# A change to a kernel

A Trainium2 kernel in raw Bass. Each change is traced through the code before it is run; then its result is given, and at the end why.

## The inputs

From the reference program:

~~~python
D_MODEL = 1024
BATCH = 1
SEQ = 512
DEPTH = 1
DEC_BATCH = 8
DEC_SEQ = 16
PAST_LEN = 128
CHUNK = 64
N_HEADS = 8
HEAD_DIM = 64
V_DIM = 2 * HEAD_DIM
QK_WIDTH = N_HEADS * 2 * HEAD_DIM
ATTN_WIDTH = N_HEADS * V_DIM
ATTN_SCALE = HEAD_DIM ** -0.5
Q_BLOCK = 128
C_CONV = D_MODEL
CONV_K = 31
SPLITS = [QK_WIDTH, 2 * QK_WIDTH, 2 * QK_WIDTH + ATTN_WIDTH, 2 * QK_WIDTH + ATTN_WIDTH + 2 * C_CONV]
W_IN_COLS = SPLITS[-1] + 2 * D_MODEL
PEER_HEADS = 8
N_KEYS = 128
N_EXPERTS = N_KEYS * N_KEYS
PEER_TOPK = 16
D_KEY = 256
D_KEY_HALF = D_KEY // 2
PEER_BLOCK = 128
EPS = 1e-6
NEG_INF = -1e30
kernel_name = "chunk_causal_diffattn_conformer_peer"
_drawn_inputs = setup_inputs
def setup_inputs(seed: int = 0) -> dict:
    key = jax.random.key(seed)
    ks = jax.random.split(key, 32)
    f32 = jnp.float32
    def nrm(k, shape, scale):
        return jax.random.normal(k, shape, f32) * scale
    L = DEPTH
    return {
        "x_prompt": nrm(ks[0], (BATCH, SEQ, D_MODEL), 1.0),
        "x_sample": nrm(ks[1], (DEC_BATCH, DEC_SEQ, D_MODEL), 1.0),
        "cache_k": nrm(ks[2], (L, DEC_BATCH, PAST_LEN, N_HEADS, 2, HEAD_DIM), 1.0),
        "cache_v": nrm(ks[3], (L, DEC_BATCH, PAST_LEN, N_HEADS, V_DIM), 1.0),
        "cache_conv": nrm(ks[4], (L, DEC_BATCH, CONV_K - 1, C_CONV), 1.0),
        "g_mix": 1.0 + nrm(ks[5], (L, D_MODEL), 0.02),
        "w_in": nrm(ks[6], (L, D_MODEL, W_IN_COLS), D_MODEL ** -0.5),
        "b_gate": nrm(ks[7], (L, 2 * D_MODEL), 0.01),
        "g_qn": 1.0 + nrm(ks[8], (L, HEAD_DIM), 0.02),
        "g_kn": 1.0 + nrm(ks[9], (L, HEAD_DIM), 0.02),
        "lam_q1": nrm(ks[10], (L, HEAD_DIM), 0.1),
        "lam_k1": nrm(ks[11], (L, HEAD_DIM), 0.1),
        "lam_q2": nrm(ks[12], (L, HEAD_DIM), 0.1),
        "lam_k2": nrm(ks[13], (L, HEAD_DIM), 0.1),
        "g_sub": 1.0 + nrm(ks[14], (L, V_DIM), 0.02),
        "w_attn_out": nrm(ks[15], (L, ATTN_WIDTH, D_MODEL), ATTN_WIDTH ** -0.5),
        "w_dw": nrm(ks[16], (L, CONV_K, 1, C_CONV), CONV_K ** -0.5),
        "b_dw": nrm(ks[17], (L, C_CONV), 0.01),
        "g_cln": 1.0 + nrm(ks[18], (L, C_CONV), 0.02),
        "b_cln": nrm(ks[19], (L, C_CONV), 0.01),
        "w_conv_out": nrm(ks[20], (L, C_CONV, D_MODEL), C_CONV ** -0.5),
        "w_out": nrm(ks[21], (L, D_MODEL, D_MODEL), D_MODEL ** -0.5),
        "g_ffn": 1.0 + nrm(ks[22], (L, D_MODEL), 0.02),
        "w_pq": nrm(ks[23], (L, D_MODEL, PEER_HEADS * D_KEY), D_MODEL ** -0.5),
        "sub_keys": nrm(ks[24], (L, PEER_HEADS, 2, N_KEYS, D_KEY_HALF), D_KEY_HALF ** -0.5),
        "expert_u": nrm(ks[25], (L, N_EXPERTS, D_MODEL), D_MODEL ** -0.5),
        "expert_v": nrm(ks[26], (L, N_EXPERTS, D_MODEL), PEER_HEADS ** -0.5),
    }
def setup_inputs(seed=0):
    import zlib
    import numpy as np
    out = dict(_drawn_inputs(seed))
    spreads = {}
    factors = {'b_gate': 6.527,
     'g_qn': 3.113,
     'lam_q1': 132.067,
     'g_sub': 37.352,
     'b_dw': 3.855,
     'g_cln': 43.871,
     'b_cln': 83.431,
     'lam_q2': 28.728,
     'g_ffn': 16.35,
     'lam_k2': 8.0}
    for name, (base, spread) in spreads.items():
        noise = np.random.default_rng([zlib.crc32(name.encode()), seed]).standard_normal(out[name].shape)
        drawn = base * np.exp(spread * noise) if base else spread * noise
        out[name] = __import__('jax').numpy.asarray(drawn.astype(out[name].dtype))
    for name, factor in factors.items():
        out[name] = (out[name] * factor).astype(out[name].dtype)
    return out
~~~

## The kernel

This version passes the check below. Parts that the changes do not touch are left out, as marked.

~~~python
import math
from contextlib import ExitStack
import concourse.bass as bass
from concourse import mybir
ALU = mybir.AluOpType
ACT = mybir.ActivationFunctionType
AX_X = mybir.AxisListType.X
F32 = mybir.dt.float32
U32 = mybir.dt.uint32
P = 128
D = 1024
DT = D // P
PROMPT = 512
TOK = 640
TILES = TOK // P
PT = PROMPT // P
CHUNK = 64
HEADS = 8
DH = 64
STREAMS = 8
NEW = 16
PAST = 128
# ... lines 23 to 26 left out
SCALE = DH ** -0.5
# ... lines 28 to 35 left out
U_LEN = HIST + PROMPT + STREAMS * (HIST + NEW)
US = HIST + PROMPT
C_GMIX, C_BGATE, C_BDW, C_GCLN, C_BCLN, C_GFFN, C_GSUB = 0, 8, 24, 32, 40, 48, 56
C_M, C_NM, C_SEL, C_DW = 57, 58, 59, 59 + 2 * HEADS - 1
# ... lines 40 to 42 left out
class Chain:
    def __init__(self, eng, sem):
        self.eng, self.sem, self.n = eng, sem, 0
    def did(self, instruction):
        self.n += 1
        instruction.then_inc(self.sem, 1)
    def settled(self):
        self.eng.wait_ge(self.sem, self.n)
    def restart(self):
        self.settled()
        self.eng.sem_clear(self.sem)
        self.n = 0
class Memory:
    def __init__(self, nc, ctx):
        def sb(name, shape, dt=F32):
            return ctx.enter_context(nc.sbuf_tensor(name, shape, dt))
        slab_a = sb("slab_a", [P, DT * TOK])
        slab_d = sb("slab_d", [P, DT * TOK])
        slab_e = sb("slab_e", [P, DT * TOK])
# ... lines 62 to 68 stand in the diff
        self.ident = sb("ident", [P, P])
        self.ones = sb("ones", [P, P])
        self.lam = sb("lam", [P, 16])
        self.small = sb("small", [P, 64])
        self.psum = ctx.enter_context(nc.psum_tensor("psum", [P, 8, 512], F32))
        channels = lambda s: s[:, :].rearrange("p (c t) -> p c t", c=DT)
        tiles = lambda s: s[:, :].rearrange("p (i n) -> p i n", i=TILES)
        self.xnT, self.h = channels(slab_a), tiles(slab_a)
        self.v, self.mT = tiles(slab_d), channels(slab_d)
        self.oT, self.xn2 = channels(slab_e), tiles(slab_e)
        self.qkT = slab_qk[:, :].rearrange("p (g t) -> p g t", g=2 * HEADS)
        self.scores = slab_qk[:, :].rearrange("p (n k) -> p n k", k=2 * NKEYS)
# ... lines 81 to 83 left out
        self.acc_s = self.work[:, 7168:8192].rearrange("p (c n q) -> p c n q", c=DT, n=STREAMS)
        self.wk = [slab_w[:, s * DT * WCH:(s + 1) * DT * WCH].rearrange("p (c n) -> p c n", c=DT) for s in range(2)]
        self.wu = [slab_w[:, s * D:(s + 1) * D].rearrange("p (c n) -> p c n", c=DT) for s in range(8)]
        self.wo = [slab_w[:, s * 4 * D:(s + 1) * 4 * D].rearrange("p (c n) -> p c n", c=DT) for s in range(2)]
        self.w_dw = cols[:, C_DW:C_DW + DT * TAPS].rearrange("p (c k) -> p c k", c=DT)
    def col(self, c, j=0):
        return self.cols[:, bass.ds(c + j, 1)]
def by_channels(w, c0, n):
    return w.rearrange("(c p) n -> p c n", p=P)[:, :, bass.ds(c0, n)]
def columns_of(t):
    return t[:, 0:PROMPT], t[:, PROMPT:TOK]
# ... lines 95 to 97 left out
def project(nc, ctx, m, xT, w_in, cols_d, rows_d, ident_d, cc_T, k_p, k_s, v_p, v_s, c_p, c_s):
# ... lines 99 to 112 left out
    work, psum, xnT, uT, wk = m.work, m.psum, m.xnT, m.uT, m.wk
# ... lines 114 to 118 left out
    acc = work[:, 5120:5120 + PROMPT]
    product = work[:, 5632:5632 + D].rearrange("p (c n q) -> p c n q", c=DT, n=STREAMS)
    sg = [work[:, 3840 + s * TOK:3840 + (s + 1) * TOK] for s in range(2)]
    zsum, zvar, zstd, zr = [m.small[:, 4 * k:4 * k + 4] for k in range(4)]
# ... lines 123 to 128 left out
    def _(sp):
        sp.dma_start(m.cols[:, :], cols_d).then_inc(consts_in, 16)
        sp.dma_start(m.rows[:, :], rows_d).then_inc(consts_in, 16)
        sp.dma_start(m.ident[:, :], ident_d).then_inc(consts_in, 16)
# ... lines 133 to 137 left out
        for j in range(DT):
            sp.dma_start(uT[:, j, US:].rearrange("p (b t) -> p b t", b=STREAMS)[:, :, 0:HIST],
                         cc_T[j]).then_inc(hist_in, 16)
        with sp.Fori(1, DT // 2) as c:
# ... lines 142 to 149 left out
        with sp.Fori(1, NCH // 2) as c:
# ... lines 151 to 154 left out
    def _(pool):
# ... lines 156 to 160 left out
        for j in range(DT):
            pool.dma_start(c_p[j], uT[:, j, US - HIST:US]).then_inc(c_stored, 16)
            pool.dma_start(c_s[j], uT[:, j, US:].rearrange("p (b t) -> p b t", b=STREAMS)[:, :, NEW:]).then_inc(c_stored, 16)
        streams = uT[:, :, US:].rearrange("p c (n t) -> p c n t", n=STREAMS)
        for k in range(TAPS):
            w = m.w_dw[:, :, k:k + 1, None].to_broadcast([P, DT, STREAMS, NEW])
            if k == 0:
                nc.gpsimd.tensor_tensor(m.acc_s, streams[:, :, :, 0:NEW], w, ALU.mult).then_inc(s_tap, 1)
            else:
                nc.gpsimd.tensor_tensor(product, streams[:, :, :, k:k + NEW], w, ALU.mult).then_inc(s_tap, 1)
# ... lines 171 to 174 left out
        pool.dma_start(v_p.rearrange("(i p) n -> p i n", p=P), m.v[:, 0:PT, :]).then_inc(v_stored, 16)
        pool.dma_start(v_s, m.v[:, PT, :]).then_inc(v_stored, 16)
# ... lines 177 to 181 left out
    def _(pe):
# ... lines 183 to 195 left out
        def turn(c, n, first):
# ... lines 197 to 199 left out
            for g in range(2):
                last = nc.tensor.transpose(psum[:, 5 + n % 2, g * P:(g + 1) * P], zq[n % 2][:, g * P:(g + 1) * P],
                                           m.ident[:, :])
            last.then_inc(zT_ps, 1)
        def qk_body(c, first):
            for n in range(2 * TILES):
                s, i = divmod(n, TILES)
# ... lines 207 to 214 left out
        def glu_body(c, first):
            for s in range(2):
# ... lines 217 to 219 left out
                for part in range(2):
                    for k in range(DT):
                        w = wk[s][:, k, part * P:(part + 1) * P]
                        nc.tensor.matmul(psum[:, glu[s][part], :], w, xnT[:, k, 0:PROMPT],
                                         start=(k == 0), stop=(k == DT - 1))
                        last = nc.tensor.matmul(psum[:, glu[s][2], part * P:(part + 1) * P], w, xnT[:, k, PROMPT:TOK],
# ... lines 226 to 228 left out
        with pe.Fori(1, DT // 2) as c:
# ... lines 230 to 232 left out
        with pe.Fori(1, QK // 2) as c:
            qk_body(c, False)
        with pe.Fori(QK // 2, NCH // 2) as c:
            for n in range(2 * TILES):
                s, i = divmod(n, TILES)
# ... lines 238 to 242 left out
    def _(act):
# ... lines 244 to 250 left out
        def gates(c, s, first):
# ... lines 252 to 254 left out
            nc.scalar.activation(sg[s][:, 0:PROMPT], psum[:, glu[s][1], :], ACT.Sigmoid)
            nc.scalar.activation(sg[s][:, PROMPT:TOK], psum[:, glu[s][2], P:2 * P], ACT.Sigmoid).then_inc(gate_ready, 1)
        for s in range(2):
            gates(0, s, True)
        with act.Fori(1, DT // 2) as c:
            for s in range(2):
                gates(c, s, False)
        def conv_out(j):
            act.wait_ge(tap, TAPS * j + TAPS)
            nc.scalar.activation(m.yT[:, bass.ds(j, 1), 0:PROMPT].rearrange("p a t -> p (a t)"), acc, ACT.Identity,
                                 bias=m.col(C_BDW, j)).then_inc(acc_free, 1)
        def turned(c, n):
            s, i = divmod(n, TILES)
            act.wait_ge(zT_ps, 2 * TILES * c + (n + 1))
            nc.scalar.activation(m.qkT[:, bass.ds(4 * c + 2 * s, 2), i * P:(i + 1) * P],
                                 psum[:, 5 + n % 2, 0:WCH].rearrange("p (g t) -> p g t", g=2), ACT.Copy).then_inc(zT_free, 1)
        def store(c, n):
            s, i = divmod(n, TILES)
            act.wait_ge(z_ready, 2 * TILES * c + (n + 1))
            col = bass.ds(2 * WCH * c + (s * WCH - D), WCH)
            dst = k_p[i * P:(i + 1) * P, col] if i < PT else k_s[:, col]
            act.dma_start(dst, zq[n % 2]).then_inc(k_stored[n % 2], 16)
        for kind in range(2):
            with act.Fori(kind * QK // 4, (kind + 1) * QK // 4) as c:
# ... lines 279 to 295 left out
    def _(dve):
        steps = Chain(dve, dve_did)
        dve.wait_ge(consts_in, 48)
        lam = m.lam
        for k in range(2):
            a = m.rows[:, R_LAM + 2 * k * DH:R_LAM + (2 * k + 1) * DH]
            b = m.rows[:, R_LAM + (2 * k + 1) * DH:R_LAM + (2 * k + 2) * DH]
            steps.did(nc.vector.tensor_tensor(zg[:, k * DH:(k + 1) * DH], a, b, ALU.mult))
        steps.settled()
        steps.did(nc.vector.tensor_reduce(lam[:, 0:2], zg[:, 0:2 * DH].rearrange("p (k d) -> p k d", k=2), AX_X, ALU.add))
        steps.settled()
        dve.wait_ge(sq_used, DT)
        for (a, b) in zip(columns_of(rB), (psum[:, 0, :], psum[:, 1, 0:P])):
            nc.vector.tensor_scalar(a, b, 1.0 / D, EPS, ALU.mult, ALU.add).then_inc(var_ready, 1)
        dve.wait_ge(std_ready, 1)
        steps.did(nc.vector.reciprocal(rB, std))
        steps.settled()
        for c in range(DT):
            nc.vector.scalar_tensor_tensor(xnT[:, c, :], xnT[:, c, :], m.col(C_GMIX + c), rB, ALU.mult, ALU.mult).then_inc(xnT_ready, 1)
        with dve.Fori(0, DT // 2) as c:
            for s in range(2):
                dve.wait_ge(gate_ready, 2 * c + (s + 1))
                nc.vector.tensor_tensor(uT[:, bass.ds(2 * c + s, 1), HIST:US].rearrange("p a t -> p (a t)"),
                                        psum[:, glu[s][0], :], sg[s][:, 0:PROMPT], ALU.mult)
                streams = uT[:, bass.ds(2 * c + s, 1), US:].rearrange("p a (b t) -> p (a b) t", b=STREAMS)[:, :, HIST:]
                nc.vector.tensor_tensor(streams, psum[:, glu[s][2], 0:P].rearrange("p (b t) -> p b t", b=STREAMS),
                                        sg[s][:, PROMPT:TOK].rearrange("p (b t) -> p b t", b=STREAMS),
                                        ALU.mult).then_inc(u_ready, 1)
        dve.wait_ge(hist_zero, 1)
        def taps(c, n):
            for k in range(n * TAPS // (2 * TILES), (n + 1) * TAPS // (2 * TILES)):
                w = m.w_dw[:, bass.ds(c, 1), k:k + 1].rearrange("p a k -> p (a k)")
                u = uT[:, bass.ds(c, 1), k:k + PROMPT].rearrange("p a t -> p (a t)")
                if k == 0:
                    dve.wait_ge(acc_free, c + 1)
                    nc.vector.tensor_scalar(acc, u, w, None, ALU.mult).then_inc(tap, 1)
                else:
                    dve.wait_ge(tap, TAPS * c + k)
                    nc.vector.scalar_tensor_tensor(acc, u, w, acc, ALU.mult, ALU.add).then_inc(tap, 1)
        for kind in range(2):
            gain = m.rows[:, R_GQ + kind * DH:R_GQ + (kind + 1) * DH]
            steps.restart()
            with dve.Fori(kind * QK // 4, (kind + 1) * QK // 4) as c:
                for n in range(2 * TILES):
                    i = n % TILES
                    dve.wait_ge(z_sq, 2 * TILES * c + (n + 1))
                    steps.did(nc.vector.tensor_reduce(zsum, groups(zs[n % 2]), AX_X, ALU.add))
                    steps.settled()
                    nc.vector.tensor_scalar(zvar, zsum, 1.0 / DH, EPS, ALU.mult, ALU.add).then_inc(z_var, 1)
                    steps.did(nc.vector.tensor_tensor(groups(zg), groups(psum[:, i, 0:WCH]),
                                                      gain[:, None, :].to_broadcast([P, 4, DH]), ALU.mult))
                    dve.wait_ge(z_std, 2 * TILES * c + (n + 1))
                    steps.did(nc.vector.reciprocal(zr, zstd))
# ... lines 349 to 353 left out
                    nc.vector.tensor_tensor(groups(zq[n % 2]), groups(zg),
                                            zr[:, :, None].to_broadcast([P, 4, DH]), ALU.mult).then_inc(z_ready, 1)
                    taps(c, n)
                steps.restart()
        with dve.Fori(QK // 2, NCH // 2) as c:
            for n in range(2 * TILES):
                s, i = divmod(n, TILES)
                dve.wait_ge(z_ps, 2 * TILES * c + (n + 1))
                nc.vector.tensor_copy(m.v[:, i, bass.ds(2 * WCH * c + (s * WCH - 2 * D), WCH)],
                                      psum[:, i, 0:WCH]).then_inc(z_ready, 1)
def attend(nc, ctx, m, ck_T, cv, v_s):
# ... lines 365 to 367 left out
    laid = sem("laid")
    bd_zero, bd_ready, lam_exp, lam_ready = sem("bd_zero"), sem("bd_ready"), sem("lam_exp"), sem("lam_ready")
    names = ("logits", "max_ready", "exp_ready", "probs", "probsT_ps", "probsT", "out_ps", "out_done")
    s_ps, s_max, s_exp, s_prob, s_pT, s_pTs, s_out, s_done = [sem("s_" + n) for n in names]
    p_ps, p_max, p_exp, p_prob, p_pT, p_pTs, p_out, p_done = [sem("p_" + n) for n in names]
    masked, head_ready = sem("masked"), sem("head_ready")
    tap, acc_free = sem("tap"), sem("acc_free2")
    dve_did = sem("dve_did2")
    work, psum, slab_w, small = m.work, m.psum, m.slab_w, m.small
    T = PAST + NEW
    UNIT = HEADS // 2
# ... lines 379 to 387 stand in the diff
    diffT = [work[:, 3584 + s * 512:4096 + s * 512] for s in range(2)]
    acc = work[:, 4608:4608 + PROMPT]
    sp_probs = [work[:, 5248 + s * T:5248 + (s + 1) * T] for s in range(2)]
    bd = [work[:, 5536 + s * 256:5792 + s * 256] for s in range(2)]
    kn = [work[:, 6048 + s * P:6176 + s * P].rearrange("p (h q) -> p h q", h=HEADS) for s in range(2)]
    sprobsT = [work[:, 6304 + s * 256:6560 + s * 256] for s in range(2)]
    mx = [small[:, 16 + 4 * s:18 + 4 * s] for s in range(2)]
    nmx = [small[:, 24 + 4 * s:26 + 4 * s] for s in range(2)]
    den = [small[:, 32 + 4 * s:34 + 4 * s] for s in range(2)]
# ... lines 397 to 402 stand in the diff
    def _(sp):
        def load(s, b):
            sp.dma_start(slab_w[:, s * 3072:s * 3072 + 1024], ck_T[bass.ds(b, 1)].rearrange("a p n -> (a p) n")).then_inc(cache_in[s], 16)
            sp.dma_start(slab_w[:, s * 3072 + 1024:s * 3072 + 2048], cv[bass.ds(b, 1)].rearrange("a p n -> (a p) n")).then_inc(cache_in[s], 16)
            sp.dma_start(slab_w[0:NEW, s * 3072 + 2048:s * 3072 + 3072], v_s[bass.ds(b * NEW, NEW), :]).then_inc(cache_in[s], 16)
        for s in range(2):
            load(s, s)
        with sp.Fori(1, STREAMS // 2) as c:
            for s in range(2):
                sp.wait_ge(s_out, LU * c + (2 * s - 2))
                load(s, 2 * c + s)
    @block.gpsimd
    def _(pool):
        nc.gpsimd.memset(acc, 0.0).then_inc(acc_free, 1)
        for s in range(2):
            nc.gpsimd.memset(bd[s], 0.0).then_inc(bd_zero, 1)
        pool.wait_ge(bd_zero, 2)
        def lay(s, b):
            new = bass.ds(b * NEW + PROMPT, NEW)
            for k in range(2):
                rows = slice(k * DH, (k + 1) * DH)
# ... lines 424 to 493 stand in the diff
            if i == 0:
                pe.wait_ge(head_ready, 2 * c + (s + 1))
            if u >= 2:
                pe.wait_ge(p_exp, U * c + (u - 1))
            for j in range(2):
                rows = slice(j * DH, (j + 1) * DH)
                last = nc.tensor.matmul(psum[:, 2 * (u % 2) + j, 0:n], qh[s][rows, i * P:(i + 1) * P], kh[s][rows, 0:n],
                                        start=True, stop=True)
            last.then_inc(p_ps, 1)
        def turn(c, u):
            i = u % PT
            pe.wait_ge(p_prob, U * c + (u + 1))
            if u >= 2:
                pe.wait_ge(p_pTs, U * c + (u - 1))
            for k in range(i + 1):
                last = nc.tensor.transpose(psum[:, 4 + u % 2, k * P:(k + 1) * P], diff[u % 2][:, k * P:(k + 1) * P], m.ident[:, :])
            last.then_inc(p_pT, 1)
# ... lines 511 to 531 stand in the diff
        def stream_exp(c, u):
# ... lines 533 to 559 stand in the diff
            if u >= 2:
                act.wait_ge(p_prob, U * c + (u - 1))
            for j in range(2):
                last = nc.scalar.activation(probs[u % 2][:, j, 0:n], psum[:, 2 * (u % 2) + j, 0:n], ACT.Exp,
                                            bias=nmx[u % 2][:, j:j + 1], scale=SCALE, accum_out=den[u % 2][:, j:j + 1])
            last.then_inc(p_exp, 1)
        def copy(c, u):
            n = (u % PT + 1) * P
            act.wait_ge(p_pT, U * c + (u + 1))
# ... lines 569 to 578 stand in the diff
        def conv_out(c):
            act.wait_ge(tap, TAPS * c + TAPS)
            nc.scalar.activation(m.yT[:, bass.ds(c + DT // 2, 1), 0:PROMPT].rearrange("p a t -> p (a t)"), acc, ACT.Identity,
                                 bias=m.col(C_BDW, c + DT // 2)).then_inc(acc_free, 1)
# ... lines 583 to 596 stand in the diff
        steps = Chain(dve, dve_did)
        lam = m.lam
        dve.wait_ge(lam_exp, 1)
        steps.did(nc.vector.tensor_scalar(lam[:, 6:7], lam[:, 3:4], -LAMBDA_INIT, None, ALU.add))
        steps.settled()
        steps.did(nc.vector.tensor_tensor(minus_lam, lam[:, 6:7], lam[:, 2:3], ALU.subtract))
        steps.settled()
        steps.did(nc.vector.scalar_tensor_tensor(row_sign, m.col(C_M), minus_lam, m.col(C_NM), ALU.mult, ALU.add))
# ... lines 605 to 628 stand in the diff
            dve.wait_ge(p_ps, U * c + (u + 1))
            nc.vector.memset(psum[0:CHUNK, b:b + 2, n - CHUNK:n], NEG).then_inc(masked, 1)
            dve.wait_ge(masked, U * c + (u + 1))
            steps.did(nc.vector.reduce_max(mx[u % 2], psum[:, b:b + 2, 0:n], AX_X))
            steps.settled()
            nc.vector.tensor_scalar(nmx[u % 2], mx[u % 2], -SCALE, None, ALU.mult).then_inc(p_max, 1)
        def combine(c, u):
            n = (u % PT + 1) * P
            dve.wait_ge(p_exp, U * c + (u + 1))
            steps.did(nc.vector.reciprocal(rden[u % 2], den[u % 2]))
            steps.settled()
            steps.did(nc.vector.tensor_scalar(second[:, 0:n], probs[u % 2][:, 1, 0:n], rden[u % 2][:, 1:2], minus_lam,
                                              ALU.mult, ALU.mult))
            steps.settled()
            if u >= 2:
                dve.wait_ge(p_pT, U * c + (u - 1))
            nc.vector.scalar_tensor_tensor(diff[u % 2][:, 0:n], probs[u % 2][:, 0, 0:n], rden[u % 2][:, 0:1], second[:, 0:n],
                                           ALU.mult, ALU.add).then_inc(p_prob, 1)
        def taps(c, u):
            for k in range(u * TAPS // U, (u + 1) * TAPS // U):
                w = m.w_dw[:, bass.ds(c + DT // 2, 1), k:k + 1].rearrange("p a k -> p (a k)")
                row = m.uT[:, bass.ds(c + DT // 2, 1), k:k + PROMPT].rearrange("p a t -> p (a t)")
                if k == 0:
                    dve.wait_ge(acc_free, c + 1)
                    nc.vector.tensor_scalar(acc, row, w, None, ALU.mult).then_inc(tap, 1)
                else:
                    dve.wait_ge(tap, TAPS * c + k)
                    nc.vector.scalar_tensor_tensor(acc, row, w, acc, ALU.mult, ALU.add).then_inc(tap, 1)
# ... lines 657 to 664 stand in the diff
def merge(nc, ctx, m, x, w_in, w_ao, w_co, w_out):
    def sem(name):
        return ctx.enter_context(nc.semaphore(name))
    w_landed = [sem(f"unit_landed{s}") for s in range(4)]
    wo_landed, x_in = [sem("wo_landed0"), sem("wo_landed1")], sem("x_in")
    o_sq, o_sum, o_var, o_std, o_rstd, o_spread, o_ready = [sem("o_" + n) for n in ("sq", "sum", "var", "std", "rstd", "spread", "ready")]
    y_sum, y_centred, y_sq, y_sq_sum, y_var, y_std, y_norm, y_ready = [
        sem("y_" + n) for n in ("sum", "centred", "sq", "sq_sum", "var", "std", "norm", "ready")]
    gp_ps, gate_ready, gp_done = sem("gp_ps"), sem("mgate_ready"), sem("gp_done")
    h_ps, h_done, h_sq, r_std, xn2_ready, x2T_ps, x2T_done = [sem(n) for n in ("h_ps", "h_done", "h_sq", "r_std", "xn2_ready", "x2T_ps", "x2T_done")]
    r_var, gain_ready = sem("r_var"), sem("gain_ready")
    dve_did = sem("dve_did3")
    work, psum = m.work, m.psum
# ... lines 678 to 683 left out
    ss, var, hstd, rstd = [m.small[:, 16 + 2 * k:17 + 2 * k] for k in range(4)]
# ... lines 685 to 687 left out
    def _(sp):
# ... lines 689 to 694 left out
        with sp.Fori(1, DT // 2) as c:
# ... lines 696 to 701 left out
        sp.dma_start(m.h[:, 0, :], x[PROMPT:TOK, :]).then_inc(x_in, 16)
        sp.dma_start(m.h[:, 1:, :], x[0:PROMPT, :].rearrange("(i p) n -> p i n", p=P)).then_inc(x_in, 16)
    @block.tensor
    def _(pe):
        for h in range(HEADS):
            pe.wait_ge(o_sq, h + 1)
            sel = m.cols[:, C_SEL + HEADS - 1 - h:C_SEL + 2 * HEADS - 1 - h]
            a, b = columns_of(sq[h % 2])
            nc.tensor.matmul(psum[0:HEADS, 0, :], sel, a, start=(h == 0), stop=(h == HEADS - 1))
            nc.tensor.matmul(psum[0:HEADS, 1, 0:P], sel, b, start=(h == 0), stop=(h == HEADS - 1)).then_inc(o_sum, 1)
# ... lines 712 to 717 left out
        for h in range(HEADS):
            if h >= 2:
                pe.wait_ge(o_ready, h - 1)
            sel = m.ident[0:HEADS, h:h + 1].to_broadcast([HEADS, P])
            a, b = columns_of(rB[0:HEADS, :])
# ... lines 723 to 731 left out
        pe.wait_ge(o_ready, HEADS)
        with pe.Fori(0, DT // 2) as c:
            for q in range(4):
# ... lines 735 to 740 left out
                for part, rhs in enumerate((m.xnT, (m.oT, m.yT)[q % 2])):
# ... lines 742 to 748 left out
        def turn(i):
# ... lines 750 to 752 left out
            for k in range(DT):
                last = nc.tensor.transpose(psum[:, 4 + k // 4, (k % 4) * P:(k % 4 + 1) * P], m.xn2[:, i, k * P:(k + 1) * P], m.ident[:, :])
# ... lines 755 to 769 left out
    def _(act):
        for h in range(HEADS):
            if h >= 2:
                act.wait_ge(o_sum, h - 1)
            nc.scalar.activation(sq[h % 2], m.oT[:, h, :], ACT.Square).then_inc(o_sq, 1)
        act.wait_ge(o_var, 2)
        nc.scalar.activation(std[0:HEADS, :], rB[0:HEADS, :], ACT.Sqrt).then_inc(o_std, 1)
        act.wait_ge(o_sum, HEADS)
# ... lines 778 to 784 left out
        for j in range(DT):
            act.wait_ge(y_norm, j + 1)
            nc.scalar.activation(m.yT[:, j, :], m.yT[:, j, :], ACT.Silu, bias=m.col(C_BCLN + j), scale=m.col(C_GCLN + j)).then_inc(y_ready, 1)
        with act.Fori(0, DT // 2) as c:
            for q in range(4):
# ... lines 790 to 793 left out
                bias = m.col(C_BGATE + DT * (q % 2) + q // 2, 2 * c)
                a, b = columns_of(sg[q % 2])
                nc.scalar.activation(a, psum[:, t[0], :], ACT.Sigmoid, bias=bias)
                nc.scalar.activation(b, psum[:, t[2], 0:P], ACT.Sigmoid, bias=bias).then_inc(gate_ready, 1)
        for i in range(TILES):
            act.wait_ge(h_done, i + 1)
            nc.scalar.activation(hsq, m.h[:, i, :], ACT.Square, accum_out=ss).then_inc(h_sq, 1)
# ... lines 801 to 803 left out
            for k in range(2):
                last = nc.scalar.activation(m.mT[:, 4 * k:4 * k + 4, tile_columns(i)],
                                            psum[:, 4 + k, :].rearrange("p (c t) -> p c t", c=4), ACT.Copy)
            last.then_inc(x2T_done, 1)
    @block.vector
    def _(dve):
        steps = Chain(dve, dve_did)
        nc.vector.tensor_scalar(m.lam[:, 7:8], m.col(C_GSUB), 1.0 - LAMBDA_INIT, None, ALU.mult).then_inc(gain_ready, 1)
        dve.wait_ge(gain_ready, 1)
        dve.wait_ge(o_sum, HEADS)
        for a, b in zip(columns_of(rB[0:HEADS, :]), (psum[0:HEADS, 0, :], psum[0:HEADS, 1, 0:P])):
            nc.vector.tensor_scalar(a, b, 1.0 / P, EPS, ALU.mult, ALU.add).then_inc(o_var, 1)
        dve.wait_ge(y_sum, 1)
        for a, b in zip(columns_of(muB), (psum[:, 2, :], psum[:, 3, 0:P])):
            steps.did(nc.vector.tensor_scalar(a, b, 1.0 / D, None, ALU.mult))
        dve.wait_ge(o_std, 1)
        nc.vector.reciprocal(rB[0:HEADS, :], std[0:HEADS, :]).then_inc(o_rstd, 1)
# ... lines 821 to 823 left out
        for h in range(HEADS):
            dve.wait_ge(o_spread, h + 1)
            parts = zip(columns_of(m.oT[:, h, :]), (psum[:, 4 + 2 * (h % 2), :], psum[:, 5 + 2 * (h % 2), 0:P]))
            for a, b in parts:
                last = nc.vector.scalar_tensor_tensor(a, a, m.lam[:, 7:8], b, ALU.mult, ALU.mult)
            last.then_inc(o_ready, 1)
        dve.wait_ge(y_sq_sum, DT)
        for a, b in zip(columns_of(bR), (psum[:, 0, :], psum[:, 1, 0:P])):
            nc.vector.tensor_scalar(a, b, 1.0 / D, EPS, ALU.mult, ALU.add).then_inc(y_var, 1)
        dve.wait_ge(y_std, 1)
        steps.did(nc.vector.reciprocal(bR, bstd))
        steps.settled()
        for j in range(DT):
            nc.vector.tensor_tensor(m.yT[:, j, :], m.yT[:, j, :], bR, ALU.mult).then_inc(y_norm, 1)
        steps.restart()
        with dve.Fori(0, DT // 2) as c:
            for q in range(4):
# ... lines 841 to 845 left out
                for a, g, b in zip(columns_of(dst), columns_of(sg[q % 2]), (psum[:, t[1], :], psum[:, t[2], P:2 * P])):
                    last = nc.vector.tensor_tensor(a, b, g, ALU.mult)
                if q % 2 == 0:
                    last.then_inc(gp_done, 1)
                else:
                    steps.did(last)
                    steps.settled()
                    nc.vector.tensor_tensor(m.mT[:, bass.ds(2 * c + q // 2, 1), :].rearrange("p a t -> p (a t)"), first, other,
                                            ALU.add).then_inc(gp_done, 1)
            steps.restart()
        dve.wait_ge(x_in, 32)
        for i in range(TILES):
# ... lines 858 to 862 left out
            nc.vector.tensor_scalar(var, ss, 1.0 / D, EPS, ALU.mult, ALU.add).then_inc(r_var, 1)
            dve.wait_ge(r_std, i + 1)
            steps.did(nc.vector.reciprocal(rstd, hstd))
            steps.settled()
            nc.vector.scalar_tensor_tensor(m.xn2[:, i, :], m.h[:, i, :], rstd, m.rows[:, R_GFFN:R_GFFN + D], ALU.mult,
                                           ALU.mult).then_inc(xn2_ready, 1)
def load_pair(sp, m, w_pq, sk_T, weights, keys, g, done):
    sp.dma_start(weights, by_channels(w_pq, g * P, P)).then_inc(done, 16)
    sp.dma_start(keys, sk_T[bass.ds(g, 1)].rearrange("a p n -> (a p) n")).then_inc(done, 16)
def score(nc, ctx, m, w_pq, sk_T):
# ... lines 873 to 875 left out
    q_ps, q_copied, s_ps, s_copied = sem("q_ps"), sem("q_copied"), sem("s_ps"), sem("s_copied")
    q_sb = [m.work[:, s * P:(s + 1) * P] for s in range(4)]
    keys = [m.work[:, (4 + s) * P:(5 + s) * P] for s in range(4)]
    psum = m.psum
    block = ctx.enter_context(nc.Block())
    @block.sync
    def _(sp):
        for s in range(4):
            load_pair(sp, m, w_pq, sk_T, m.wu[s], keys[s], s, landed[s])
        with sp.Fori(1, PH // 2) as c:
            for s in range(4):
                sp.wait_ge(s_ps, 4 * c + (s - 3))
                load_pair(sp, m, w_pq, sk_T, m.wu[s], keys[s], 4 * c + s, landed[s])
    @block.tensor
    def _(pe):
        def queries(c, s, first):
# ... lines 892 to 894 left out
            for k in range(DT):
                last = nc.tensor.matmul(psum[:, s, 0:P], m.wu[s][:, k, :], m.mT[:, k, PROMPT:TOK], start=(k == 0), stop=(k == DT - 1))
            last.then_inc(q_ps, 1)
        def scores(c, s, first):
# ... lines 899 to 901 left out
            nc.tensor.matmul(psum[:, 4 + s, 0:P], q_sb[s], keys[s], start=True, stop=True).then_inc(s_ps, 1)
# ... lines 903 to 909 left out
        with pe.Fori(1, PH // 2) as c:
            four(c, False)
    @block.scalar
    def _(act):
        with act.Fori(0, PH // 2) as c:
            for s in range(4):
                act.wait_ge(q_ps, 4 * c + (s + 1))
                nc.scalar.activation(q_sb[s], psum[:, s, 0:P], ACT.Copy).then_inc(q_copied, 1)
    @block.vector
    def _(dve):
        with dve.Fori(0, PH // 2) as c:
            for s in range(4):
                dve.wait_ge(s_ps, 4 * c + (s + 1))
                nc.vector.tensor_copy(m.scores_ig[:, 0, bass.ds(4 * c + s, 1), :].rearrange("p a k -> p (a k)"),
                                      psum[:, 4 + s, 0:P]).then_inc(s_copied, 1)
def retrieve(nc, ctx, m, w_pq, sk_T, exp_u, exp_v, y_p, y_s):
# ... lines 926 to 934 left out
    q_ps, q_copied, s_ps, s_copied = [sem(n) for n in ("pq_ps", "pq_copied", "ps_ps", "ps_copied")]
    dve_did = sem("dve_did6")
    work, psum, small = m.work, m.psum, m.small
    STEPS = TILES * PH
    urow = [m.slab_w[:, s * D:(s + 1) * D] for s in range(U_RING)]
# ... lines 940 to 958 left out
    nb, esum, er = [small[:, 16 + 4 * k:20 + 4 * k] for k in range(3)]
# ... lines 960 to 962 left out
    q_sb = [work[:, 4992 + s * PROMPT:4992 + (s + 1) * PROMPT] for s in range(2)]
    block = ctx.enter_context(nc.Block())
    @block.gpsimd
    def _(pool):
        passed = pool.alloc_register("passed")
        pool.reg_mov(passed, 0)
        def gather(dst, table, index, done):
            pool.reg_alu(passed, passed, 1, ALU.bitwise_xor)
            nc.gpsimd.indirect_dma_start(out=dst, out_offset=None, in_=table,
                                         in_offset=bass.IndirectOffsetOnAxis(ap=index, axis=0)).then_inc(done, 16)
# ... lines 973 to 989 left out
        with pool.Fori(1, TILES - 1) as c:
# ... lines 991 to 996 left out
    def _(sp):
        for s in range(2):
            load_pair(sp, m, w_pq, sk_T, w_pair[s], keys[s], s, landed[s])
        with sp.Fori(1, PH) as c:
            for s in range(2):
                sp.wait_ge(s_ps, 2 * c + (s - 1))
# ... lines 1003 to 1005 left out
        with sp.Fori(1, TILES) as c:
            sp.wait_ge(y_done, c + 1)
            sp.dma_start(y_p[bass.ds(c * P - P, P), :], m.h[:, bass.ds(c, 1), :].rearrange("p a n -> p (a n)")).then_inc(y_stored, 16)
        sp.wait_ge(y_stored, 16 * TILES)
    def over_tiles(eng, step):
        for h in range(PH):
            step(0, h)
        with eng.Fori(1, TILES - 1) as c:
# ... lines 1014 to 1020 left out
    def _(pe):
        def prompt_pairs(h):
            for s in range(2):
# ... lines 1024 to 1026 left out
                for k in range(DT):
                    last = nc.tensor.matmul(psum[:, 2 + s, :], w_pair[s][:, k, :], m.mT[:, k, 0:PROMPT],
                                            start=(k == 0), stop=(k == DT - 1))
                last.then_inc(q_ps, 1)
            for s in range(2):
# ... lines 1032 to 1034 left out
                for i in range(PT):
                    last = nc.tensor.matmul(psum[:, 4 + s, i * P:(i + 1) * P], q_sb[s][:, i * P:(i + 1) * P], keys[s],
                                            start=True, stop=True)
                last.then_inc(s_ps, 1)
# ... lines 1039 to 1052 left out
    def _(act):
        def copy_scores(n, s):
            nc.scalar.activation(sc[s], m.scores[:, bass.ds(n, 1), :].rearrange("p a (h k) -> p (a h) k", h=2),
                                 ACT.Copy).then_inc(sc_copied, 1)
        def exps(n, s):
            act.wait_ge(best_ready, n + 1)
            nc.scalar.activation(ex[s], bs[s], ACT.Exp, bias=nb[:, s:s + 1], accum_out=esum[:, s:s + 1]).then_inc(exp_ready, 1)
        def step(c, h):
            s = h % 2
            streams = isinstance(c, int) and c == 0
            if streams:
                for j in range(2):
                    act.wait_ge(q_ps, 2 * h + j + 1)
                    nc.scalar.activation(q_sb[j], psum[:, 2 + j, :], ACT.Copy).then_inc(q_copied, 1)
# ... lines 1067 to 1079 left out
            for k in range(TOPK):
                if not (isinstance(c, int) and PH * TOPK * c + TOPK * h + k < 4):
                    act.wait_ge(v_used, PH * TOPK * c + (TOPK * h + k - 3))
                nc.scalar.activation(diag[k % 4], m.ident[:, :], ACT.Copy, scale=wt[s][:, k:k + 1]).then_inc(diag_ready, 1)
        def copy_rows(c):
            nc.scalar.activation(xs, m.xn2[:, bass.ds(c, 1), :].rearrange("p a n -> p (a n)"), ACT.Copy).then_inc(xs_copied, 1)
# ... lines 1086 to 1091 left out
    def _(dve):
        steps = Chain(dve, dve_did)
        def top(n, q):
            s = q % 2
            did, settled = steps.did, steps.settled
            dve.wait_ge(sc_copied, n + 1)
            nc.vector.memset(er[:, 2:3], 0.0)
            for k in range(2):
                did(nc.vector.max(tv[:, k, 0:8], sc[s][:, k, :]))
            settled()
            for k in range(2):
                did(nc.vector.max_index(ti[:, k, 0:8], tv[:, k, 0:8], sc[s][:, k, :]))
                did(nc.vector.match_replace(sr[k], tv[:, k, 0:8], sc[s][:, k, :], NEG))
            settled()
            for k in range(2):
                did(nc.vector.max(tv[:, k, 8:16], sr[k]))
            settled()
            for k in range(2):
                did(nc.vector.max_index(ti[:, k, 8:16], tv[:, k, 8:16], sr[k]))
            did(nc.vector.tensor_tensor(cand.rearrange("p (a b) -> p a b", a=TOPK), tv[:, 0, :, None].to_broadcast([P, TOPK, TOPK]),
# ... lines 1112 to 1121 left out
            nc.vector.tensor_scalar(nb[:, s:s + 1], bs[s][:, 0:1], -1.0, None, ALU.mult).then_inc(best_ready, 1)
# ... lines 1123 to 1136 left out
            nc.vector.scalar_tensor_tensor(idx[q], ij[0], float(NKEYS), ij[1], ALU.mult, ALU.add).then_inc(idx_ready, 1)
# ... lines 1138 to 1140 left out
        def step(c, h):
# ... lines 1142 to 1159 left out
            nc.vector.scalar_tensor_tensor(wt[s], ex[s], er[:, s:s + 1], a_act[s], ALU.mult, ALU.mult).then_inc(w_ready, 1)
            if isinstance(c, int) and c == 0:
                for j in range(2):
                    dve.wait_ge(s_ps, 2 * h + j + 1)
                    nc.vector.tensor_copy(m.scores_ig[:, 1:, 2 * h + j, :], psum[:, 4 + j, :].rearrange("p (i k) -> p i k", i=PT)).then_inc(s_copied, 1)
# ... lines 1165 to 1222 left out
~~~

## The check

Each version is built for the chip and then run in the instruction-level simulator with its race detector on. The run must end, and the outputs must be finite and agree with the reference within bounds. A version can fail by a data race, a semaphore race, a deadlock, NaN or inf, wrong values, a read of memory that it has not written, or a refusal by the build. The simulator fills memory that was never written with NaN and refuses most reads of bytes that still belong to an earlier tile.

## Change 1, to the kernel above

~~~diff
--- before.py
+++ after.py
@@ -62,7 +62,7 @@
         slab_qk = sb("slab_qk", [P, 2 * DT * TOK])
         slab_u = sb("slab_u", [P, DT * U_LEN])
         self.slab_u = slab_u
-        self.slab_w = slab_w = sb("slab_w", [P, 8192])
+        self.slab_w = slab_w = sb("slab_w", [P, 9216])
         self.work = sb("work", [P, 8192])
         self.cols = cols = sb("cols", [P, COLS])
         self.rows = sb("rows", [P, ROWS])
@@ -379,9 +379,10 @@
     ckT = [slab_w[:, s * 3072:s * 3072 + 1024].rearrange("p (h t) -> p h t", h=HEADS) for s in range(2)]
     cvv = [slab_w[:, s * 3072 + 1024:s * 3072 + 2048].rearrange("p (h e) -> p h e", h=HEADS) for s in range(2)]
     vnew = [slab_w[0:NEW, s * 3072 + 2048:s * 3072 + 3072].rearrange("p (h e) -> p h e", h=HEADS) for s in range(2)]
-    qh = [slab_w[:, s * 1536:s * 1536 + 512] for s in range(2)]
-    kh = [slab_w[:, s * 1536 + 512:s * 1536 + 1024] for s in range(2)]
-    vh = [slab_w[:, s * 1536 + 1024:s * 1536 + 1536].rearrange("p (i e) -> p i e", i=PT) for s in range(2)]
+    HB = 6144
+    qh = [slab_w[:, HB + s * 1536:HB + s * 1536 + 512] for s in range(2)]
+    kh = [slab_w[:, HB + s * 1536 + 512:HB + s * 1536 + 1024] for s in range(2)]
+    vh = [slab_w[:, HB + s * 1536 + 1024:HB + s * 1536 + 1536].rearrange("p (i e) -> p i e", i=PT) for s in range(2)]
     probs = [work[:, s * 1024:(s + 1) * 1024].rearrange("p (m k) -> p m k", m=2) for s in range(2)]
     diff = [work[:, 2048 + s * 512:2560 + s * 512] for s in range(2)]
     second = work[:, 3072:3584]
@@ -397,6 +398,10 @@
     rden = [small[:, 40 + 4 * s:42 + 4 * s] for s in range(2)]
     minus_lam, row_sign = m.lam[:, 4:5], m.lam[:, 5:6]
     LU = 4
+    U = 2 * PT
+    s_mx, s_nmx, s_den = [[small[:, 48 + 2 * k + s:49 + 2 * k + s] for s in range(2)] for k in range(3)]
+    s_rden = [small[:, 54 + 2 * s:56 + 2 * s] for s in range(2)]
+    s_lg, s_T, s_Tn, s_o = psum[:, 7, 0:T], psum[:, 7, 144:272], psum[0:NEW, 7, 272:400], psum[:, 7, 400:464]
     bdv = lambda s: bd[s].rearrange("p (h m q) -> p h m q", h=HEADS, m=2)
     block = ctx.enter_context(nc.Block())
     @block.sync
@@ -424,70 +429,51 @@
                 nc.gpsimd.tensor_copy(bdv(s)[rows, :, k, :], m.qkT[rows, 0:HEADS, new]).then_inc(laid, 1)
                 pool.wait_ge(laid, 2 * b + (k + 1))
             nc.gpsimd.tensor_copy(kn[s], m.qkT[:, HEADS:, new]).then_inc(bd_ready, 1)
-        for s in range(2):
-            lay(s, s)
-        with pool.Fori(1, STREAMS // 2) as c:
-            for s in range(2):
-                pool.wait_ge(s_ps, LU * c + (2 * s - 2))
-                lay(s, 2 * c + s)
-        pool.wait_ge(s_out, 2 * STREAMS)
         def head(s, h):
             nc.gpsimd.tensor_copy(qh[s], m.qkT[:, bass.ds(h, 1), 0:PROMPT].rearrange("p a t -> p (a t)"))
             nc.gpsimd.tensor_copy(kh[s], m.qkT[:, bass.ds(h + HEADS, 1), 0:PROMPT].rearrange("p a t -> p (a t)"))
             nc.gpsimd.tensor_copy(vh[s], m.v[:, 0:PT, bass.ds(h * P, P)]).then_inc(head_ready, 1)
         for s in range(2):
+            lay(s, s)
             head(s, s)
         with pool.Fori(1, HEADS // 2) as c:
             for s in range(2):
-                pool.wait_ge(p_out, 2 * PT * c + PT * (s - 1))
+                pool.wait_ge(s_ps, LU * c + (2 * s - 2))
+                lay(s, 2 * c + s)
+                pool.wait_ge(p_out, U * c + PT * (s - 1))
                 head(s, 2 * c + s)
     @block.tensor
     def _(pe):
-        def stream_logits(c, u):
-            s, g = divmod(u, 2)
+        def stream_logits(c, v):
+            s, g = divmod(v, 2)
             if g == 0:
                 pe.wait_ge(cache_in[s], 48 * c + 48)
                 pe.wait_ge(bd_ready, 2 * c + (s + 1))
-            if u >= 2:
-                pe.wait_ge(s_exp, LU * c + (u - 1))
             for k in range(UNIT):
                 h = g * UNIT + k
-                out = psum[32 * k:32 * k + 32, u % 2, :]
+                out = s_lg[32 * k:32 * k + 32, :]
                 lhsT = bd[s][:, 32 * h:32 * h + 32]
                 nc.tensor.matmul(out[:, 0:PAST], lhsT, ckT[s][:, h, :], start=True, stop=True)
                 last = nc.tensor.matmul(out[:, PAST:T], lhsT, kn[s][:, h, :], start=True, stop=True)
             last.then_inc(s_ps, 1)
-        def stream_turn(c, u):
-            pe.wait_ge(s_prob, LU * c + (u + 1))
-            if u >= 2:
-                pe.wait_ge(s_pTs, LU * c + (u - 1))
-            nc.tensor.transpose(psum[:, 2 + u % 2, 0:P], sp_probs[u % 2][:, 0:PAST], m.ident[:, :])
-            nc.tensor.transpose(psum[0:NEW, 2 + u % 2, P:2 * P], sp_probs[u % 2][:, PAST:T], m.ident[:, :]).then_inc(s_pT, 1)
-        def stream_values(c, u):
-            s, g = divmod(u, 2)
-            pe.wait_ge(s_pTs, LU * c + (u + 1))
+        def stream_turn(c, v):
+            pe.wait_ge(s_prob, LU * c + (v + 1))
+            nc.tensor.transpose(s_T, sp_probs[v % 2][:, 0:PAST], m.ident[:, :])
+            nc.tensor.transpose(s_Tn, sp_probs[v % 2][:, PAST:T], m.ident[:, :]).then_inc(s_pT, 1)
+        def stream_values(c, v):
+            s, g = divmod(v, 2)
+            pe.wait_ge(s_pTs, LU * c + (v + 1))
+            if v >= 1:
+                pe.wait_ge(s_done, LU * c + v)
             for k in range(UNIT):
                 h = g * UNIT + k
-                out = psum[:, 4 + s, h * NEW:(h + 1) * NEW]
+                out = s_o[:, k * NEW:(k + 1) * NEW]
                 for j in range(2):
                     a = 32 * k + NEW * j
-                    nc.tensor.matmul(out, cvv[s][:, h, :], sprobsT[u % 2][:, a:a + NEW], start=(j == 0), stop=False)
-                    last = nc.tensor.matmul(out, vnew[s][:, h, :], sprobsT[u % 2][0:NEW, P + a:P + a + NEW],
+                    nc.tensor.matmul(out, cvv[s][:, h, :], sprobsT[v % 2][:, a:a + NEW], start=(j == 0), stop=False)
+                    last = nc.tensor.matmul(out, vnew[s][:, h, :], sprobsT[v % 2][0:NEW, P + a:P + a + NEW],
                                             start=False, stop=(j == 1))
             last.then_inc(s_out, 1)
-        with pe.Fori(0, STREAMS // 2) as c:
-            pe.wait_ge(s_done, 2 * c)
-            for u in range(LU):
-                stream_logits(c, u)
-                if u >= 1:
-                    stream_turn(c, u - 1)
-                if u >= 2:
-                    stream_values(c, u - 2)
-            stream_turn(c, LU - 1)
-            stream_values(c, LU - 2)
-            stream_values(c, LU - 1)
-        pe.wait_ge(s_done, STREAMS)
-        U = 2 * PT
         def logits(c, u):
             s, i = divmod(u, PT)
             n = (i + 1) * P
@@ -511,21 +497,32 @@
         def values(c, u):
             s, i = divmod(u, PT)
             pe.wait_ge(p_pTs, U * c + (u + 1))
+            if s == 1:
+                pe.wait_ge(p_done, U * c + (u - PT + 1))
             for k in range(i + 1):
-                last = nc.tensor.matmul(psum[:, 6 + s, i * P:(i + 1) * P], vh[s][:, k, :], diffT[u % 2][:, k * P:(k + 1) * P],
+                last = nc.tensor.matmul(psum[:, 6, i * P:(i + 1) * P], vh[s][:, k, :], diffT[u % 2][:, k * P:(k + 1) * P],
                                         start=(k == 0), stop=(k == i))
             last.then_inc(p_out, 1)
         with pe.Fori(0, HEADS // 2) as c:
-            pe.wait_ge(p_done, 2 * c)
             for u in range(U):
                 logits(c, u)
+                v = u // 2
+                if u % 2 == 0:
+                    stream_logits(c, v)
                 if u >= 1:
                     turn(c, u - 1)
+                if u % 2 == 1:
+                    stream_turn(c, v)
                 if u >= 2:
                     values(c, u - 2)
+                    if u % 2 == 0:
+                        stream_values(c, v - 1)
             turn(c, U - 1)
+            stream_values(c, LU - 1)
             values(c, U - 2)
             values(c, U - 1)
+            pe.wait_ge(s_done, LU * c + LU)
+            pe.wait_ge(p_done, U * c + U)
     @block.scalar
     def _(act):
         nc.scalar.activation(m.lam[:, 2:4], m.lam[:, 0:2], ACT.Exp).then_inc(lam_exp, 1)
@@ -533,27 +530,19 @@
             act.wait_ge(s_max, LU * c + (u + 1))
             if u >= 2:
                 act.wait_ge(s_pT, LU * c + (u - 1))
-            nc.scalar.activation(sp_probs[u % 2], psum[:, u % 2, 0:T], ACT.Exp, bias=nmx[u % 2][:, 0:1], scale=SCALE,
-                                 accum_out=den[u % 2][:, 0:1]).then_inc(s_exp, 1)
+            nc.scalar.activation(sp_probs[u % 2], s_lg, ACT.Exp, bias=s_nmx[u % 2], scale=SCALE,
+                                 accum_out=s_den[u % 2]).then_inc(s_exp, 1)
         def stream_copy(c, u):
             act.wait_ge(s_pT, LU * c + (u + 1))
             if u >= 2:
                 act.wait_ge(s_out, LU * c + (u - 1))
-            nc.scalar.activation(sprobsT[u % 2][:, 0:P], psum[:, 2 + u % 2, 0:P], ACT.Copy)
-            nc.scalar.activation(sprobsT[u % 2][0:NEW, P:2 * P], psum[0:NEW, 2 + u % 2, P:2 * P], ACT.Copy).then_inc(s_pTs, 1)
-        def stream_out(c, s):
-            act.wait_ge(s_out, LU * c + 2 * (s + 1))
-            nc.scalar.activation(m.oT[:, :, bass.ds(2 * NEW * c + (PROMPT + NEW * s), NEW)],
-                                 psum[:, 4 + s, 0:P].rearrange("p (h q) -> p h q", h=HEADS), ACT.Copy).then_inc(s_done, 1)
-        with act.Fori(0, STREAMS // 2) as c:
-            for u in range(LU):
-                stream_exp(c, u)
-                if u >= 1:
-                    stream_copy(c, u - 1)
-            stream_copy(c, LU - 1)
-            for s in range(2):
-                stream_out(c, s)
-        U = 2 * PT
+            nc.scalar.activation(sprobsT[u % 2][:, 0:P], s_T, ACT.Copy)
+            nc.scalar.activation(sprobsT[u % 2][0:NEW, P:2 * P], s_Tn, ACT.Copy).then_inc(s_pTs, 1)
+        def stream_out(c, v):
+            s, g = divmod(v, 2)
+            act.wait_ge(s_out, LU * c + (v + 1))
+            nc.scalar.activation(m.oT[:, g * UNIT:(g + 1) * UNIT, bass.ds(2 * NEW * c + (PROMPT + NEW * s), NEW)],
+                                 s_o.rearrange("p (h q) -> p h q", h=UNIT), ACT.Copy).then_inc(s_done, 1)
         def exps(c, u):
             n = (u % PT + 1) * P
             act.wait_ge(p_max, U * c + (u + 1))
@@ -569,10 +558,11 @@
             if u >= 2:
                 act.wait_ge(p_out, U * c + (u - 1))
             nc.scalar.activation(diffT[u % 2][:, 0:n], psum[:, 4 + u % 2, 0:n], ACT.Copy).then_inc(p_pTs, 1)
-        def out(c, s):
-            act.wait_ge(p_out, U * c + PT * (s + 1))
-            nc.scalar.activation(m.oT[:, bass.ds(2 * c + s, 1), 0:PROMPT].rearrange("p a t -> p (a t)"), psum[:, 6 + s, :],
-                                 ACT.Copy).then_inc(p_done, 1)
+        def out(c, u):
+            s, i = divmod(u, PT)
+            act.wait_ge(p_out, U * c + (u + 1))
+            nc.scalar.activation(m.oT[:, bass.ds(2 * c + s, 1), i * P:(i + 1) * P].rearrange("p a t -> p (a t)"),
+                                 psum[:, 6, i * P:(i + 1) * P], ACT.Copy).then_inc(p_done, 1)
         def streams_out(j):
             nc.scalar.activation(m.yT[:, bass.ds(j, 1), PROMPT:TOK].rearrange("p a (n q) -> p (a n) q", n=STREAMS),
                                  m.acc_s[:, bass.ds(j, 1)].rearrange("p a n q -> p (a n) q"), ACT.Identity, bias=m.col(C_BDW, j))
@@ -583,14 +573,24 @@
             streams_out(c + DT // 2)
         with act.Fori(0, HEADS // 2) as c:
             for u in range(U):
+                v = u // 2
                 exps(c, u)
+                if u % 2 == 0:
+                    stream_exp(c, v)
                 if u >= 1:
                     copy(c, u - 1)
+                if u % 2 == 1:
+                    stream_copy(c, v)
+                if u >= 2:
+                    out(c, u - 2)
+                    if u % 2 == 0:
+                        stream_out(c, v - 1)
                 if u == PT:
                     streams_out(c)
             copy(c, U - 1)
-            for s in range(2):
-                out(c, s)
+            stream_out(c, LU - 1)
+            out(c, U - 2)
+            out(c, U - 1)
             conv_out(c)
     @block.vector
     def _(dve):
@@ -605,24 +605,16 @@
         steps.restart()
         def stream_max(c, u):
             dve.wait_ge(s_ps, LU * c + (u + 1))
-            steps.did(nc.vector.reduce_max(mx[u % 2][:, 0:1], psum[:, u % 2, 0:T], AX_X))
+            steps.did(nc.vector.reduce_max(s_mx[u % 2], s_lg, AX_X))
             steps.settled()
-            nc.vector.tensor_scalar(nmx[u % 2][:, 0:1], mx[u % 2][:, 0:1], -SCALE, None, ALU.mult).then_inc(s_max, 1)
+            nc.vector.tensor_scalar(s_nmx[u % 2], s_mx[u % 2], -SCALE, None, ALU.mult).then_inc(s_max, 1)
         def stream_scale(c, u):
             dve.wait_ge(s_exp, LU * c + (u + 1))
-            steps.did(nc.vector.reciprocal(rden[u % 2][:, 0:1], den[u % 2][:, 0:1]))
+            steps.did(nc.vector.reciprocal(s_rden[u % 2][:, 0:1], s_den[u % 2]))
             steps.settled()
-            steps.did(nc.vector.tensor_scalar(rden[u % 2][:, 1:2], rden[u % 2][:, 0:1], row_sign, None, ALU.mult))
+            steps.did(nc.vector.tensor_scalar(s_rden[u % 2][:, 1:2], s_rden[u % 2][:, 0:1], row_sign, None, ALU.mult))
             steps.settled()
-            nc.vector.tensor_scalar(sp_probs[u % 2], sp_probs[u % 2], rden[u % 2][:, 1:2], None, ALU.mult).then_inc(s_prob, 1)
-        with dve.Fori(0, STREAMS // 2) as c:
-            for u in range(LU):
-                stream_max(c, u)
-                if u >= 1:
-                    stream_scale(c, u - 1)
-            stream_scale(c, LU - 1)
-            steps.restart()
-        U = 2 * PT
+            nc.vector.tensor_scalar(sp_probs[u % 2], sp_probs[u % 2], s_rden[u % 2][:, 1:2], None, ALU.mult).then_inc(s_prob, 1)
         def maxima(c, u):
             n = (u % PT + 1) * P
             b = 2 * (u % 2)
@@ -657,8 +649,12 @@
         with dve.Fori(0, HEADS // 2) as c:
             for u in range(U):
                 maxima(c, u)
+                if u % 2 == 0:
+                    stream_max(c, u // 2)
                 if u >= 1:
                     combine(c, u - 1)
+                if u % 2 == 1:
+                    stream_scale(c, u // 2)
                 taps(c, u)
             combine(c, U - 1)
             steps.restart()
~~~

### Trace

1. The hunks in order.
- `slab_w` grows from 8192 to 9216 columns.
- `qh`, `kh`, `vh` move to `HB = 6144`, ending at 6144+3072 = 9216.
- New names: `U`, `s_mx`/`s_nmx`/`s_den`/`s_rden` in `small` columns 48 to 57, and `s_lg`, `s_T`, `s_Tn`, `s_o`, all in PSUM bank 7.
- Pool: `lay` and `head` share one loop, and the wait `s_out, 2 * STREAMS` goes.
- PE: stream work interleaves with prompt work; the waits on `s_exp`, on `s_pTs` in `stream_turn`, and `s_done, 2 * c` go. `values` uses bank 6 for both heads.
- ACT: `out` copies one 128-column block per unit, and `stream_out` one half of the heads per unit.
- DVE: `stream_max` and `stream_scale` join the prompt loop.

2. Space. The slabs a, d, e take 3·20480 = 61440 bytes per partition, and `slab_qk` takes 40960. `slab_u` is 8·910·4 = 29120, taking HIST as TAPS-1 = 30. `slab_w` is 36864 and `work` 32768. `cols` is about 322·4 = 1288 and `rows` about 1408·4 = 5632, both inferred from their named fields, as COLS and ROWS are left out. `ident` and `ones` take 1024, `lam` and `small` 320. The total is about 209400 against about 208 KiB, so it fits by roughly 3.4 KB.

3. Overlap in SBUF. Stream loads end at 3072+3072 = 6144, exactly where `HB` starts. `sp_probs` 5248:5536, `bd` 5536:6048, `kn` 6048:6304 and `sprobsT` 6304:6816 avoid `probs`, `diff`, `second`, `diffT` and `acc`, which end at 5120. `acc_s` starts at 7168. In `small`, `rden` ends at 46 and the new names run 48 to 58 of 64. Disjoint.

4. Pool reuse. For c=1, s=0, `lay` waits `s_ps` 2, so both readers of `bd[0]` are finished; `head` waits `p_out` 8-4 = 4, all four units of head slot 0. For s=1 the waits are 4 and 8. At c=3 they are 10 and 20, then 12 and 24. Slots `qh` and `kh` are read by matmuls issued before the counted value matmuls, and the Trainium skill's TensorE page says matmuls complete in program order. Pool no longer waits for the streams to finish, but `head` no longer shares bytes with the caches. SP's refill waits `s_out` 2 and 4 at c=1, after both readers of its slot.

5. Could the new interleave deadlock? PE at u=2 runs `stream_values(0)`, which needs `s_pTs` 1 from `stream_copy(0)` at ACT's u=1. That needs `s_pT` 1 from PE's u=1, which needs `s_prob` 1 from DVE's u=1, which needs `s_exp` 1 from ACT's u=0. All are earlier. At u=6 `stream_values(2)` needs `s_done` 2, from `stream_out(1)` at ACT's u=4. In the tail, `stream_values(3)` needs `s_pTs` 4 (ACT u=7) and `s_done` 3 (ACT u=6). `values(7)` needs `p_done` 4, from `out(3)` at ACT's u=5. PE then waits `s_done` 4c+4 and `p_done` 8c+8, which ACT supplies after its last copies. No cycle.

6. Byte reuse in bank 7. `s_lg` is rewritten by `stream_logits(v)` after `stream_turn(v-1)` waited `s_prob`, hence after the exp and the max. `s_T` is rewritten by `stream_turn(v)` after `stream_values(v-1)` waited `s_pTs`. `s_o` is guarded by `pe.wait_ge(s_done, LU * c + v)`, and v=0 by the loop-end wait. Each byte range is ordered. Bits: every accumulation group of `s_o` is four consecutive matmuls with no other `start` between, so its partial sum is not lost. Statistics: `s_nmx` is rewritten after `stream_scale(v-2)` waited `s_exp`, and `s_den` after `s_pT`.

7. Bytes are not enough in PSUM. The skill's PSUM page says any two of PE, ACT and DVE on one bank and quadrant at once collide, even in disjoint columns. Does anything keep `stream_logits(c, 1)` apart from `stream_copy(c, 0)`? PE at u=1 ends with `stream_turn(0)` incrementing `s_pT` to 1. ACT then reads `psum[:, 7, 144:272]`. PE's next work at u=2 is `logits(2)`, which waits `p_exp` ≥ 1, already raised by ACT at u=0. Then comes `stream_logits(0, 1)`: g is 1, so it waits on nothing, and the removed `s_exp` wait would not have covered this copy either. It writes `psum[32k:32k+32, 7, 0:144]` over all four quadrants. The first PE wait on `s_pTs` is in `stream_values(0)`, later. PE's write and ACT's read of bank 7 are therefore unordered, already at c=0.

8. The same question for bank 6. `values(c, 1)` waits `p_pTs` ≥ 2, raised by `copy(1)` at ACT's u=2. ACT next reaches `out(0)` in that same u=2, which waits only `p_out` ≥ 1 and reads `psum[:, 6, 0:128]`. PE writes `psum[:, 6, 128:256]` from u=3. `values` waits `p_done` only when `s == 1`, so for u=1 no line orders the two. For u=4 the wait is `p_done` ≥ 1, while `out(3)` may still be reading; the wait covers only its own column block. The old code had banks `6 + s`, read only after the head's four units.

9. A third pair in bank 7: `stream_values(0)` at u=2 writes columns 400:464 after `s_pTs` 1, while DVE's `stream_max(1)` reads columns 0:144 after `s_ps` 2. PE issues `stream_logits(1)` before `stream_values(0)`, and nothing waits for `s_max` between. Also unordered.

10. Chain counts. Per c the DVE does 8 maxima, 4 stream maxima, 8·2 in combine and 4·2 in scale, 36 in all, then `steps.restart()` settles before clearing. The clear is ordered.

11. Weighing. Space, counts, byte lifetimes and values all close. What remains is banks 6 and 7 being shared by PE with ACT and DVE with no semaphore between disjoint column ranges, met in the first trip, in steps 7 to 9. If the detector works only on byte ranges, the version passes; the Trainium skill does not say how the detector counts. With bank conflicts counted as races, the forecast is a PSUM bank conflict, first in bank 7 between `stream_logits(0, 1)` and `stream_copy(0, 0)`, or nearby in bank 6.

Verdict before the run: it fails with a data race (chance of passing: 42 in 100).

### Result

The version failed with a data race.

~~~text
PsumBankConflict: PSUM bank conflict (core 0): Activation READ(psum) and the earlier PE WRITE(psum) both use PSUM bank 7, partitions 0-31, and nothing orders them: the earlier instruction is PE instruction #851 and engine Activation is only synchronized with PE instructions through #847.
Prior Instruction I-3068 :  PE Matmult out=[dt.float32@psum_set+3712:[[4096, 32], [1, 16]]] in=[dt.float32@work_set+6112:[[8192, 128], [1, 16]], dt.float32@work_set+5664:[[8192, 128], [1, 32]]] start_tensor_calc=True stop_tensor_calc=True tile_size=(128, 32) tile_position=(0, 0) 
Current Instruction I-3308 : ACT Activation wait:S[s_probsT_ps]>=R[Activation_tmp_3296] out=[dt.float32@work_set+6304:[[8192, 128], [1, 128]]] in=[dt.float32@psum_set+3728:[[4096, 128], [1, 128]], 0, 1, 0] func=ActivationFunctionType.Copy 
~~~

## Trying a fix

Step 7 holds: bank offset 128 with `bd[0]` at 5664 is `stream_logits(0, 1)`, #851; offset 144 into 6304 is `stream_copy(0, 0)`, synchronized only through #847. Steps 8 and 9 name siblings; `stream_out` against `stream_turn` is another. A repair must order each bank handover, since no bank is free.

~~~diff
--- before.py
+++ after.py
@@ -450,4 +450,6 @@
                 pe.wait_ge(cache_in[s], 48 * c + 48)
                 pe.wait_ge(bd_ready, 2 * c + (s + 1))
+            if v >= 1:
+                pe.wait_ge(s_pTs, LU * c + v)
             for k in range(UNIT):
                 h = g * UNIT + k
@@ -459,4 +461,6 @@
         def stream_turn(c, v):
             pe.wait_ge(s_prob, LU * c + (v + 1))
+            if v >= 1:
+                pe.wait_ge(s_done, LU * c + v)
             nc.tensor.transpose(s_T, sp_probs[v % 2][:, 0:PAST], m.ident[:, :])
             nc.tensor.transpose(s_Tn, sp_probs[v % 2][:, PAST:T], m.ident[:, :]).then_inc(s_pT, 1)
@@ -464,6 +468,6 @@
             s, g = divmod(v, 2)
             pe.wait_ge(s_pTs, LU * c + (v + 1))
-            if v >= 1:
-                pe.wait_ge(s_done, LU * c + v)
+            if v < LU - 1:
+                pe.wait_ge(s_exp, LU * c + (v + 2))
             for k in range(UNIT):
                 h = g * UNIT + k
@@ -498,6 +502,6 @@
             s, i = divmod(u, PT)
             pe.wait_ge(p_pTs, U * c + (u + 1))
-            if s == 1:
-                pe.wait_ge(p_done, U * c + (u - PT + 1))
+            if u >= 1:
+                pe.wait_ge(p_done, U * c + u)
             for k in range(i + 1):
                 last = nc.tensor.matmul(psum[:, 6, i * P:(i + 1) * P], vh[s][:, k, :], diffT[u % 2][:, k * P:(k + 1) * P],
~~~

Bank 7 now passes through logits, max, exp, previous values, previous out, turn and copy, each PE step waiting for the last reader. Bank 6 alternates `values` and `out`. The loop-end waits cover the first unit of a trip. Every new wait needs ACT or DVE work whose own inputs PE issued earlier, so no cycle appears. Space is unchanged. The main risk is a second fault outside these banks, in left-out lines or in the new interleave. Chance of passing: 88 in 100.

The patched version passed the check.

The run confirms that the waits clear both banks' conflicts under the detector; the patched version was not run on a chip. They are a cure and keep the interleaving. PE gives up overlap with `out`, `stream_copy`, `stream_exp` and `stream_out`. One reading is false: "Steps 8 and 9 name siblings". Step 9's pair was already ordered; `stream_exp(c, v + 1)` was the reader exposed to `stream_values(c, v)`. No hunk was tested alone.

## Why change 1 failed

The rule comes from the Trainium skill's PSUM page: two engines may not use one bank and quadrant at once, even in disjoint columns, so each handover of a bank needs an order. Before the change the stream loop ended before the prompt loop began. Inside it logits, transposes and outputs had banks of their own, alternating, with waits on `s_exp`, `s_pTs` and `s_done`. In the prompt loop each head slot wrote its own bank `6 + s`, read only after its four units.

A chip would be harmed when the two overlap: the page reports `PSUM_COLLISION`, status 1004, and wrong data in the colliding read.

The trace in hindsight. The forecast of failure was right. Step 7 decided it and named the reported pair exactly.

Step 9 ends falsely in "Also unordered". PE has no wait on `s_max` there, but another wait orders the pair. PE runs `turn(c, 1)` before `stream_values(c, 0)`, and it waits `p_prob` ≥ 2 at c=0. DVE raises that in `combine(c, 1)`, after `stream_max(c, 1)` and its `steps.settled()`. Step 11 repeats the claim by resting on "steps 7 to 9". The real partner of that write was ACT's `stream_exp(c, 1)`, which neither `p_prob` nor `s_pTs` covers; the patched version waits for it on `s_exp`.

Step 8's bank 6 conflict holds by the code, but the message does not show it. In the patched version `values` waits for the `out` of the unit before it. The result settles step 11's doubt about whether disjoint columns count. Step 2 partly rested on the left-out COLS and ROWS.

To carry over. When a change packs several stages into one PSUM bank, check each cross-engine pair by bank and quadrant, not by column range. Before calling a pair unordered, follow waits in the neighbouring interleaved calls too.
